# A change to a kernel

A Trainium2 kernel in Tile for eight cores. Each change is traced through the code before it is run; then its result is given, and at the end why.

## The inputs

From the reference program:

~~~python
D_MODEL = 1024
BATCH = 1
SEQ = 2048
DEPTH = 1
D_MIX = D_MODEL
D_CONV = D_MIX // 2
CONV_GROUPS = 8
CONV_WIDTH = 3
D_DELTA = D_MIX - D_CONV
DN_HEADS = 4
DN_HEAD_DIM = D_DELTA // DN_HEADS
DN_CONV_WIDTH = 4
DN_CHUNK = 64
N_GROUPS = 4
EXPERTS_PER_GROUP = 8
N_EXPERTS = N_GROUPS * EXPERTS_PER_GROUP
TOP_K = 2
D_EXPERT = D_MODEL // 4
MOE_BLOCK = 128
LN_EPS = 1e-5
RMS_EPS = 1e-6
DEEP_ALPHA = (2 * DEPTH) ** 0.25
DEEP_BETA = (8 * DEPTH) ** -0.25
IN_SPLITS = [D_CONV, D_CONV, D_CONV, 3 * D_DELTA, D_DELTA, DN_HEADS, DN_HEADS]
D_IN = sum(IN_SPLITS)
kernel_name = "hymba_conv_gdn_hiermoe_deepnorm_adaln"
_drawn_inputs = setup_float32
def setup_float32(seed: int = 0) -> dict:
    key = jax.random.key(0)
    ks = jax.random.split(key, 24)
    f32 = jnp.float32
    nrm = lambda k, shape, s: jax.random.normal(k, shape, f32) * s
    dt = jnp.exp(jax.random.uniform(ks[10], (DEPTH, DN_HEADS), f32, math.log(1e-3), math.log(1e-1)))
    return {
        "x": nrm(ks[0], (BATCH, SEQ, D_MODEL), 1.0),
        "c": nrm(ks[1], (BATCH, D_MODEL), 1.0),
        "w_ada": nrm(ks[2], (DEPTH, D_MODEL, 6 * D_MODEL), D_MODEL ** -0.5),
        "b_ada": nrm(ks[3], (DEPTH, 6 * D_MODEL), 0.01),
        "w_in": nrm(ks[4], (DEPTH, D_MODEL, D_IN), D_MODEL ** -0.5),
        "conv_w": nrm(ks[5], (DEPTH, CONV_WIDTH, D_CONV), CONV_WIDTH ** -0.5),
        "conv_norm_w": 1.0 + nrm(ks[6], (DEPTH, D_CONV), 0.01),
        "dn_conv_w": nrm(ks[7], (DEPTH, DN_CONV_WIDTH, 3 * D_DELTA), DN_CONV_WIDTH ** -0.5),
        "dn_A_log": jnp.log(jax.random.uniform(ks[8], (DEPTH, DN_HEADS), f32, 1.0, 16.0)),
        "dn_dt_bias": dt + jnp.log(-jnp.expm1(-dt)),
        "dn_norm_w": 1.0 + nrm(ks[9], (DEPTH, DN_HEAD_DIM), 0.01),
        "w_out": nrm(ks[11], (DEPTH, D_MIX, D_MODEL), D_MIX ** -0.5 * DEEP_BETA),
        "ln1_g": 1.0 + nrm(ks[12], (DEPTH, D_MODEL), 0.01),
        "ln1_b": nrm(ks[13], (DEPTH, D_MODEL), 0.01),
        "w_grp": nrm(ks[14], (DEPTH, D_MODEL, N_GROUPS), D_MODEL ** -0.5),
        "b_grp": nrm(ks[15], (DEPTH, N_GROUPS), 0.01),
        "w_exp": nrm(ks[16], (DEPTH, D_MODEL, N_EXPERTS), D_MODEL ** -0.5),
        "b_exp": nrm(ks[17], (DEPTH, N_EXPERTS), 0.01),
        "w_gate": nrm(ks[18], (DEPTH, N_EXPERTS, D_MODEL, D_EXPERT), D_MODEL ** -0.5),
        "w_up": nrm(ks[19], (DEPTH, N_EXPERTS, D_MODEL, D_EXPERT), D_MODEL ** -0.5),
        "w_down": nrm(ks[20], (DEPTH, N_EXPERTS, D_EXPERT, D_MODEL), D_EXPERT ** -0.5 * DEEP_BETA),
        "ln2_g": 1.0 + nrm(ks[21], (DEPTH, D_MODEL), 0.01),
        "ln2_b": nrm(ks[22], (DEPTH, D_MODEL), 0.01),
    }
def setup_float32(seed=0):
    import zlib
    import numpy as np
    out = dict(_drawn_inputs(seed))
    spreads = {}
    factors = {'b_ada': 3.171,
     'conv_norm_w': 8.0,
     'dn_norm_w': 8.0,
     'ln1_g': 3.837,
     'ln1_b': 3.66,
     'b_grp': 33.462,
     'b_exp': 8.0,
     'ln2_g': 30.684,
     'ln2_b': 31.103}
    for name, (base, spread) in spreads.items():
        noise = np.random.default_rng([zlib.crc32(name.encode()), seed]).standard_normal(out[name].shape)
        drawn = base * np.exp(spread * noise) if base else spread * noise
        out[name] = __import__('jax').numpy.asarray(drawn.astype(out[name].dtype))
    for name, factor in factors.items():
        out[name] = (out[name] * factor).astype(out[name].dtype)
    return out
def setup_inputs():
    return {k: jnp.asarray(v).astype(jnp.bfloat16) for k, v in setup_float32(0).items()}
~~~

## The kernel

This version passes the check below. Parts that the changes do not touch are left out, as marked.

~~~python
import numpy as np
from concourse import mybir
import concourse.bass as bass
from concourse.libnrt import CoreAddress, get_dma_mask_from_physical, logical_to_physical_core_id
F32, F16, BF, FR = mybir.dt.float32, mybir.dt.float16, mybir.dt.bfloat16, mybir.dt.float32r
ALU, ACT = mybir.AluOpType, mybir.ActivationFunctionType
G8 = [list(range(8))]
CAP = 48
ALPHA = 2.0 ** 0.25
LN_EPS, RMS_EPS = 1e-5, 1e-6
def input_shard_spec():
    return {}
# ... lines 13 to 23 left out
def kernel(tc, ins, outs):
# ... lines 25 to 30 left out
    V, S, G, T = nc.vector, nc.scalar, nc.gpsimd, nc.tensor
    def mm(o, l, r, start=True, stop=True):
        return T.matmul(o, l, r, start=start, stop=stop)
    def rsqrt(o, i, eps, tmp, scale=1.0):
        S.activation(tmp, i, ACT.Ln, bias=eps, scale=scale)
        S.activation(o, tmp, ACT.Exp, scale=-0.5)
    def silu(o, p, th, pc):
        V.tensor_scalar(pc, p, -40.0, None, ALU.max)
        S.activation(th, pc, ACT.Exp, scale=-1.0)
        S.activation(th, th, ACT.Ln, bias=1.0)
        S.activation(th, th, ACT.Exp, scale=-1.0)
# ... lines 42 to 44 left out
    with top:
        per = top.enter_context(tc.sbuf_pool(name="persist", bufs=1))
        S.preload_act_table_set("natural_log_exp_and_others")
        epst = per.tile([128, 3], F32, name="epst")
        V.memset(epst[:, 2:3], LN_EPS / ALPHA ** 2)
# ... lines 50 to 54 left out
        ident, triu = K16[:, 0:128], K16[:, 128:256]
        blk64 = K16[:, 9 * 128:1280]
        ident32, triu32 = K32[:, 0:128], K32[:, 128:256]
        identb = per.tile([128, 128], BF, name="identb")
        ones32 = per.tile([128, 128], F32, name="ones32")
        onesb = per.tile([128, 128], FR, name="onesb")
        modT = per.tile([128, 8, 6], F32, name="modT")
        modT48 = modT[:].rearrange("p r i -> p (r i)")
        prm = per.tile([128, 128], F32, name="prm")
        prmB = per.tile([128, 37], F32, name="prmB")
        xt = per.tile([128, 2, 1024], BF, name="xt")
        wo16 = per.tile([128, 8, 1024], F16, name="wo16", tag="wo16")
        wt = [per.tile([128, 6144], BF, name=f"wt{g}", tag=f"wt{g}") for g in range(4)]
        wr = per.tile([128, 8, 36], BF, name="wr")
        yT = per.tile([128, 8, 256], F16, name="yT")
        psp = top.enter_context(tc.psum_pool(name="ps", bufs=1))
        pmx = []
        with tc.manual_schedule(engines={mybir.EngineType.SP, mybir.EngineType.PE, mybir.EngineType.Pool}), tc.sbuf_pool(name="ph1", bufs=1) as p1, tc.sbuf_pool(name="wk", bufs=2) as wk:
            cnt = [0, 0, 5]
            def ps(dt=F32, n=512):
                cnt[0] += 1
                if cnt[0] % cnt[2] == 4:
                    return psp.tile([128, n], dt, name="ps", tag="pq3", bufs=1)
                return psp.tile([128, n], dt, name="ps", tag="ps", bufs=4)
            def pf(dt=F32, n=512):
                cnt[1] += 1
                return psp.tile([128, n], dt, name="pf", tag=f"pq{cnt[1] % 3}", bufs=1)
            prow = p1.tile([128, 128], BF, name="prow")
            prowB = p1.tile([37, 128], BF, name="prowB")
            crow = p1.tile([8, 128], BF, name="crow")
            browA = p1.tile([2, 128], BF, name="browA")
            browB = p1.tile([4, 128], BF, name="browB")
            wadaA = p1.tile([128, 8, 256], BF, name="wadaA", tag="hT")
            wadaB = p1.tile([128, 8, 512], BF, name="wadaB", tag="vkuw")
            xh = p1.tile([3, 1024], BF, name="xh", tag="Lm")
            wz = p1.tile([128, 8, 520], BF, name="wz")
            alog = p1.tile([128, 2, 4], BF, name="alog")
# ... lines 92 to 97 left out
            rows = 0
            prow_at = {}
            for nm, r in (("conv_w", 12), ("dn_conv_w", 48)):
                ap = ins[nm][0].rearrange("t (m p) -> (t m) p", p=128)
                prow_at[nm] = rows
                nc.sync.dma_start(out=prow[rows:rows + r, :], in_=ap)
                rows += r
# ... lines 105 to 119 left out
            for i, nm in enumerate(("dn_A_log", "dn_dt_bias")):
                nc.sync.dma_start(out=alog[:, i, :], in_=ins[nm][0:1, :].to_broadcast([128, 4]))
            V.memset(ones32[:], 1.0)
            V.tensor_copy(onesb[:], ones32[:])
            V.tensor_copy(identb[:], ident)
# ... lines 125 to 128 left out
            mm(pc[:, 0:8], crow[:], ident[0:8, 0:8])
            silu(cs[:, 0], pc[:, 0:8], cs[:, 0], cs[:, 1])
            V.tensor_copy(cT, cs[:, 0])
            V.tensor_tensor(cl, cs[:, 0], cT, ALU.subtract)
# ... lines 133 to 147 left out
            V.tensor_copy(modT48[:, 0:16], mA)
# ... lines 149 to 165 left out
            brb = p1.tile([1, 36], BF, name="brb")
# ... lines 167 to 171 left out
            mm(pp[:, 0:rows], prow[0:rows, :], identb[0:rows, 0:rows])
            V.tensor_copy(prm[:, 0:rows], pp[:, 0:rows])
            at = prow_at
            diagc = p1.tile([128, 12, 128], BF, name="diagc")
            dgq, dgk, dgv = [p1.tile([128, 16, 128], BF, name=n, tag=n) for n in ("dgq", "dgk", "dgv")]
            def build(eng, d, col):
# ... lines 178 to 181 left out
                else:
                    S.activation(d, identb[:], ACT.Copy, scale=prm[:, col:col + 1])
# ... lines 184 to 191 left out
            V.tensor_scalar_add(s1p[:], modT48[:, 8:16], 1.0)
            pxh = ps(BF, 1024)
# ... lines 194 to 196 left out
            for q in range(2):
                p = pf(BF, 1024)
# ... lines 199 to 204 left out
            V.tensor_tensor(hh[:, :, 0:3], pxh_v, s1p[:].unsqueeze(2).to_broadcast([128, 8, 3]), ALU.mult)
            V.tensor_tensor(hh[:, :, 0:3], hh[:, :, 0:3], modT48[:, 0:8].unsqueeze(2).to_broadcast([128, 8, 3]), ALU.add)
            V.tensor_scalar_mul(hT[:, :, 1:4], hh[:, :, 0:3], hm[:, 0:1])
            for k in range(8):
                src = px[k // 4][:, (k % 4) * 256:(k % 4) * 256 + 256]
                if k % 3 == 2:
                    S.activation(hT[:, k, 4:260], src, ACT.Identity, bias=modT48[:, k:k + 1], scale=s1p[:, k:k + 1])
                else:
                    V.tensor_scalar(hT[:, k, 4:260], src, s1p[:, k:k + 1], modT48[:, k:k + 1], ALU.mult, ALU.add)
# ... lines 214 to 232 left out
            decT16 = p1.tile([128, 4, 2, 128], F16, name="decT16")
            erow = p1.tile([128, 4, 256], F16, name="erow")
            def gates1():
                V.tensor_copy(dtb[:], alog[:, 1, :])
                V.tensor_tensor(sa[:], ba[:, :, 4:8], dtb[:].unsqueeze(1).to_broadcast([128, 2, 4]), ALU.add)
                V.tensor_scalar(sb_[:], sa[:], -1.0, None, ALU.mult)
                V.tensor_tensor(sb_[:], sb_[:], sa[:], ALU.min)
                S.activation(sb_[:], sb_[:], ACT.Exp)
                S.activation(sb_[:], sb_[:], ACT.Ln, bias=1.0)
                S.activation(aexp[:], alog[:, 0, :], ACT.Exp)
                V.scalar_tensor_tensor(sg[:], sa[:], 0.0, sb_[:], ALU.max, ALU.add)
                V.scalar_tensor_tensor(sg[:], sg[:], -1.0, aexp[:].unsqueeze(1).to_broadcast([128, 2, 4]), ALU.mult, ALU.mult)
                V.tensor_scalar(lnb[:], ba[:, :, 0:4], -40.0, None, ALU.max)
                S.activation(lnb[:], lnb[:], ACT.Exp, scale=-1.0)
                S.activation(lnb[:], lnb[:], ACT.Ln, bias=1.0)
                S.activation(beta[:], lnb[:], ACT.Exp, scale=-1.0)
                V.tensor_scalar(lnb[:], lnb[:], -1.0, None, ALU.mult)
            def gates2():
# ... lines 251 to 257 left out
                S.activation(egc[:], gc[:], ACT.Exp)
                S.activation(eend[:], ge[:], ACT.Exp)
                V.tensor_copy(eIe[:].rearrange("p (h c) -> p c h", c=2), eend[:])
                V.tensor_scalar(ngc[:], gc[:], -1.0, None, ALU.mult)
                V.tensor_tensor(ekend[:], ge[:], gc[:], ALU.subtract)
                S.activation(ekend[:], ekend[:], ACT.Exp)
                V.tensor_tensor(scw[:], beta[:], egc[:], ALU.mult)
            def decay_rows(hp):
                pr = ps()
                for h2 in range(2):
                    for c in range(2):
                        mm(pr[:, (h2 * 2 + c) * 128:(h2 * 2 + c + 1) * 128], sg[:, c, hp * 2 + h2:hp * 2 + h2 + 1].to_broadcast([128, 128]), triu32)
                return pr
            def decays(hp):
                pr = decay_rows(hp)
                dec = wk.tile([128, 2, 2, 128], F32, name="dec", tag="th", bufs=5)
                for h2 in range(2):
                    for c in range(2):
                        V.tensor_scalar(dec[:, h2, c], pr[:, (h2 * 2 + c) * 128:(h2 * 2 + c + 1) * 128], gc[:, c, hp * 2 + h2:hp * 2 + h2 + 1], 0.0, ALU.subtract, ALU.max)
                for h2 in range(2):
                    for c in range(2):
                        S.activation(dec16[:, hp * 2 + h2, c], dec[:, h2, c], ACT.Exp, scale=-1.0, bias=lnb[:, c, hp * 2 + h2:hp * 2 + h2 + 1])
            def decays_t(hp):
                pr = decay_rows(hp)
                decT = wk.tile([128, 2, 2, 128], F32, name="decT", tag="th", bufs=5)
                for h2 in range(2):
                    for c in range(2):
                        V.tensor_scalar(decT[:, h2, c], pr[:, (h2 * 2 + c) * 128:(h2 * 2 + c + 1) * 128], gc[:, c, hp * 2 + h2:hp * 2 + h2 + 1], 0.0, ALU.subtract, ALU.min)
                sl = slice(hp * 2, hp * 2 + 2)
                S.activation(erow[:, sl].rearrange("p h t -> p (h t)"), pr[:], ACT.Exp)
                S.activation(decT16[:, sl], decT[:], ACT.Exp)
                G.tensor_tensor(decT16[:, sl].rearrange("p h c t -> p (h c) t"), decT16[:, sl].rearrange("p h c t -> p (h c) t"),
                                triu.unsqueeze(1).to_broadcast([128, 4, 128]), ALU.mult)
            raws = {}
            def proj(col0, hp):
                raw = wk.tile([128, 2, 260], F16, name="raw", bufs=4)
                for i in range(2):
                    p = ps()
                    inproj(p[:, 0:259], col0 + (hp * 2 + i) * 128)
                    S.copy(raw[:, i, 1:260], p[:, 0:259])
                raws[col0, hp] = raw
            def taps(col0, dg, dst, hp):
                raw = raws[col0, hp]
                pcv = ps()
                for i in range(2):
                    m = hp * 2 + i
                    for tap in range(4):
                        mm(pcv[:, i * 256:i * 256 + 256], dg[:, tap * 4 + m, :], raw[:, i, 1 + tap:257 + tap], tap == 0, tap == 3)
                th = wk.tile([128, 512], F32, name="th", tag="th", bufs=5)
                pc = wk.tile([128, 512], F32, name="pc", tag="th", bufs=5)
# ... lines 308 to 312 left out
            def l2sq(dst, hp):
                f = dst[:, hp * 2:hp * 2 + 2].rearrange("p h t -> p (h t)")
                sq = wk.tile([128, 512], FR, name="sq")
                V.tensor_tensor(sq[:], f, f, ALU.mult)
                sqs[hp] = sq
            def l2n(dst, hp, cst):
# ... lines 319 to 321 left out
                rs = wk.tile([128, 512], F32, name="rs", tag="th", bufs=5)
                lt = wk.tile([128, 512], F32, name="lt", tag="th", bufs=5)
# ... lines 324 to 341 left out
            def prep_vk(hp):
                pv = ps(F16, 1024)
                for i in range(4):
                    h, c = hp * 2 + i // 2, i % 2
                    T.transpose(pv[:, i * 128:i * 128 + 128], vT[:, h, c * 128:c * 128 + 128], ident)
                    T.transpose(pv[:, 512 + i * 128:640 + i * 128], kT[:, h, c * 128:c * 128 + 128], ident)
                units = [(i, hp * 2 + i // 2, i % 2, hp * 4 + i, pv[:, 512 + i * 128:640 + i * 128]) for i in range(4)]
                for i, h, c, u, kps in units:
                    S.activation(vkb[:, u, 0:128], pv[:, i * 128:i * 128 + 128], ACT.Copy, scale=beta[:, c, h:h + 1])
                    S.activation(vkb[:, u, 128:256], kps, ACT.Copy, scale=scw[:, c, h:h + 1])
                for i, h, c, u, kps in units:
                    V.tensor_scalar(ke[:, u, :], kps, ekend[:, c, h:h + 1], None, ALU.mult)
            def prep_qk(hp):
# ... lines 355 to 358 left out
                V.tensor_tensor(qkT[:, hp * 4:hp * 4 + 4].rearrange("p a b -> p (a b)"), p[:], flat(decT16, hp), ALU.mult)
# ... lines 360 to 362 left out
            wrg = per.tile([128, 8, 36], F32, name="wrg")
            rbias = per.tile([36, 1], F32, name="rbias")
# ... lines 365 to 370 left out
            def load_expert(j):
                wexp[j] = per.tile([128, 6144], BF, name=f"wexp{j}", tag=f"wt{j}")
# ... lines 373 to 376 left out
            def zblock(m):
                pz = pf()
                yield from ginproj(pz[:, 0:259], 3072 + m * 128)
                th = wk.tile([128, 512], F32, name="thz")
                silu(zz[:, m, :], pz[:, 3:259], th[:, 0:256], th[:, 256:512])
            def modB_send():
                ppB = pf()
                mm(ppB[:, 0:37], prowB[:], identb[0:37, 0:37])
                V.tensor_copy(prmB[:], ppB[:, 0:37])
# ... lines 386 to 390 left out
            blkb = p1.tile([128, 128], FR, name="blkb")
            wr32 = p1.tile([128, 8, 36], F32, name="wr32")
            def modB_use():
                V.tensor_copy(modT48[:, 16:48], mB)
                g1v = per.tile([128, 8], F32, name="g1v")
                V.tensor_scalar_mul(g1v[:], modT48[:, 16:24], 1.0 / ALPHA)
                g1h = per.tile([128, 2, 8], F16, name="g1h")
                V.tensor_copy(g1h[:, 0], g1v[:])
                V.tensor_tensor(g1h[:, 1], g1v[:], g1h[:, 0], ALU.subtract)
                for hf in range(2):
                    p = pf()
                    for k in range(4):
                        for t in range(2):
                            mm(p[:, k * 128:k * 128 + 128], g1h[:, t, hf * 4 + k:hf * 4 + k + 1].to_broadcast([128, 128]), ident, t == 0, t == 1)
                    S.copy(g1r[:, hf * 512:hf * 512 + 512], p[:])
                    yield
                lg, lb = prmB[:, 0:8], prmB[:, 8:16]
                s2p = per.tile([128, 8], F32, name="s2p")
                V.tensor_scalar_add(s2p[:], modT48[:, 32:40], 1.0)
                V.tensor_tensor(G2[:], lg, s2p[:], ALU.mult)
                V.tensor_tensor(B2[:], lb, s2p[:], ALU.mult)
                V.tensor_tensor(B2[:], B2[:], modT48[:, 24:32], ALU.add)
                V.tensor_copy(blkb[:], blk64)
            def fold(k):
                w_out = wk.tile([128, 1024], BF, name="w_out")
                nc.sync.dma_start(out=w_out[:], in_=ins["w_out"][0, k * 128:k * 128 + 128])
                G.tensor_tensor(wo16[:, k], w_out[:], g1r[:], ALU.mult)
            def router_w():
                V.tensor_copy(wr32[:], wr[:])
                V.tensor_tensor(wrg[:], wr32[:], G2[:].unsqueeze(2).to_broadcast([128, 8, 36]), ALU.mult)
# ... lines 421 to 426 left out
                V.tensor_copy(rbias[:], pb[0:36, 0:1])
            def convblock(m):
# ... lines 429 to 435 left out
                S.copy(csb[:, 1:260], pC[:, 0:259])
                yield from ginproj(pU[:, 0:259], 1024 + m * 128)
                tcu = wk.tile([128, 260], F16, name="tcu")
                V.tensor_tensor(tcu[:, 1:260], csb[:, 1:260], pU[:, 0:259], ALU.mult)
                pBg = pf()
                yield from ginproj(pBg[:, 0:259], m * 128)
                bsb = wk.tile([128, 256], F32, name="bsb")
                S.copy(bsb[:], pBg[:, 3:259])
                pcv = pf()
                for tap in range(3):
                    mm(pcv[:, 0:256], diagc[:, tap * 4 + m, :], tcu[:, 2 + tap:258 + tap], tap == 0, tap == 2)
                V.tensor_tensor(y1[:, i, :], bsb[:], pcv[:, 0:256], ALU.mult)
# ... lines 448 to 454 stand in the diff
                mm(p[:], blkb[:], sq[:])
                rs = wk.tile([128, 512], F32, name="rsc", tag="thz")
                lt = wk.tile([128, 512], F32, name="ltc", tag="thz")
                rsqrt(rs[:], p[:], epst[:, 0:1], lt[:])
                for i in range(2):
                    m = mp * 2 + i
                    V.scalar_tensor_tensor(yT[:, m, :], y1[:, i, :], prmB[:, 32 + m:33 + m], rs[:, i * 256:i * 256 + 256], ALU.mult, ALU.mult)
            def outproj_conv():
                cnt[2] = 1
                pmx.extend(psp.tile([128, 512], F32, name=f"pq{i}", tag=f"pq{i}", bufs=1) for i in range(4))
                for c in range(2):
                    for hf in range(2):
                        mm(pmx[c * 2 + hf][:], identb[:], xt[:, c, hf * 512:hf * 512 + 512], True, False)
                yield
                for ks in ((0, 1), (2, 3)):
                    for c in range(2):
                        for k in ks:
                            for hf in range(2):
                                mm(pmx[c * 2 + hf][:], yT[:, k, c * 128:c * 128 + 128], wo16[:, k, hf * 512:hf * 512 + 512], False, False)
# ... lines 474 to 497 left out
            def fill(n):
                for _ in range(n):
                    next(fl, None)
# ... lines 501 to 521 left out
            slots = [
                lambda: taps(Q0, dgq, qT, 0),
                lambda: (taps(Q0, dgq, qT, 1), proj(V0, 0), fill(1)),
                lambda: (fill(1), proj(V0, 1)),
                lambda: (l2sq(qT, 0), taps(V0, dgv, vT, 0)),
                lambda: (fill(2), l2sq(qT, 1)),
                lambda: (l2n(qT, 0, QS), taps(V0, dgv, vT, 1)),
                lambda: (fill(2), l2n(qT, 1, QS)),
                lambda: (fill(1), decays_t(0), load_expert(1)),
                lambda: (fill(2), prep_vk(0)),
                lambda: (fill(1), decays_t(1)),
                lambda: (fill(2), prep_vk(1)),
                lambda: (fill(1), prep_qk(0)),
                lambda: (fill(1), prep_qk(1)),
# ... lines 536 to 539 left out
            idb = ident.unsqueeze(1).to_broadcast([128, 4, 128])
            Lbs = {}
            def mask_l(lv):
                for hp in range(2):
                    Lb = wk.tile([128, 4, 128], F16, name="Lb", bufs=8)
                    mk = K16[:, (2 + lv) * 128:(3 + lv) * 128].unsqueeze(1).to_broadcast([128, 4, 128])
# ... lines 546 to 550 left out
            for lv in range(7):
# ... lines 552 to 554 left out
                if lv == 3:
                    Ie = p1.tile([128, 4, 2, 128], F16, name="Ie", tag="dec16")
                    for hp in range(2):
                        G.tensor_tensor(Ie[:, hp * 2:hp * 2 + 2].rearrange("p h c t -> p (h c) t"), ident.unsqueeze(1).to_broadcast([128, 4, 128]),
                                        eIe[:, hp * 4:hp * 4 + 4].unsqueeze(2).to_broadcast([128, 4, 128]), ALU.mult)
                for hp in range(2):
                    Lb = Lbs[lv, hp]
                    pz = ps()
                    for i in range(4):
                        mm(pz[:, i * 128:i * 128 + 128], Lb[:, i], ident if lv == 0 else Uc[hp][:, i])
                    if lv == 0:
                        Un = wk.tile([128, 4, 128], F16, name=f"U{hp}", bufs=2)
                        Tn = wk.tile([128, 4, 128], F16, name=f"T{hp}", bufs=2)
                        V.tensor_tensor(Un[:], pz[:].rearrange("p (a b) -> p a b", a=4), idb, ALU.add)
                        V.tensor_tensor(Tn[:], Lb[:], idb, ALU.add)
                        Tc[hp], Uc[hp] = Tn, Un
                    else:
                        Z = wk.tile([128, 4, 128], F16, name="Z", bufs=3)
                        S.copy(Z[:].rearrange("p a b -> p (a b)"), pz[:])
# ... lines 574 to 578 left out
                for hp in range(2):
                    Z = Zs[hp]
                    Un = wk.tile([128, 4, 128], F16, name=f"U{hp}", bufs=2)
                    Tn = wk.tile([128, 4, 128], F16, name=f"T{hp}", bufs=2) if lv < 6 else None
# ... lines 583 to 585 left out
                    V.tensor_tensor(Un[:].rearrange("p a b -> p (a b)"), pu[:], Uc[hp][:].rearrange("p a b -> p (a b)"), ALU.add)
                    if lv < 6:
                        pt = ps()
                        for i in range(4):
                            o = pt[:, i * 128:i * 128 + 128]
                            mm(o, Z[:, i], Tc[hp][:, i], True, hp == 0)
                            if hp:
                                mm(o, ident, Tc[hp][:, i], False, True)
                        if hp:
                            S.copy(Tn[:].rearrange("p a b -> p (a b)"), pt[:])
                        else:
                            V.tensor_tensor(Tn[:].rearrange("p a b -> p (a b)"), pt[:], Tc[hp][:].rearrange("p a b -> p (a b)"), ALU.add)
                    Tc[hp], Uc[hp] = Tn, Un
                slots[2 * lv + 1]()
            for hp in range(2):
                for q in range(2):
# ... lines 602 to 604 left out
                    (S.copy if q else V.tensor_copy)(uw[:, hp * 4 + q * 2:hp * 4 + q * 2 + 2].rearrange("p a b -> p (a b)"), p[:])
            AT = p1.tile([128, 8, 128], F16, name="AT")
            A0 = p1.tile([128, 4, 128], F16, name="A0")
            Bm = p1.tile([128, 8, 128], F16, name="Bm")
            for hp in range(2):
                pa = ps()
                pb = [ps(), ps()]
                for i in range(4):
                    u = hp * 4 + i
                    mm(pa[:, i * 128:i * 128 + 128], uw[:, u, 128:256], ke[:, u, :])
                    mm(pb[i // 2][:, (i % 2) * 256:(i % 2) * 256 + 256], ke[:, u, :], uw[:, u, :])
                V.tensor_tensor(AT[:, hp * 4:hp * 4 + 4].rearrange("p a b -> p (a b)"), flat(Ie, hp), pa[:], ALU.subtract)
                for q in range(2):
                    V.tensor_tensor(A0[:, hp * 2 + q], Ie[:, hp * 2 + q, 0], pb[q][:, 128:256], ALU.subtract)
                    S.copy(Bm[:, hp * 4 + q * 2:hp * 4 + q * 2 + 2], pb[q][:].rearrange("p (c t) -> p c t", c=2)[:, :, 0:128])
# ... lines 620 to 626 stand in the diff
                mm(pA[:, h * 128:h * 128 + 128], A0[:, h], AT[:, h * 2 + 1])
                o = pB[:, h * 128:h * 128 + 128]
                mm(o, AT[:, h * 2 + 1], Bm[:, h * 2], True, False)
                mm(o, ident, Bm[:, h * 2 + 1], False, True)
            V.tensor_copy(ex[:, :, 0, 0:128], pA[:].rearrange("p (h t) -> p h t", h=4))
            S.copy(ex[:, :, 1, 0:128], pA[:].rearrange("p (h t) -> p h t", h=4))
            V.tensor_copy(ex[:, :, :, 128:192], pB[:].rearrange("p (h a t) -> p h a t", h=4, a=2))
            with tc.collective(replica_groups=G8, shared_outs=[exr[:]], sems=1) as cc:
                inc = cc.remote_dma_broadcast_einops(exr[:], ex[:].rearrange("p h a t -> p (h a) t"), remote_sem=cc.sems[0], rearrange="R p S t -> S p R t")
                cc.wait_inc(cc.sems[0], inc, acquire=[exr[:]])
            GT = p1.tile([128, 8, 128], F16, name="GT", tag="Lm")
            for hp in range(2):
                p = ps()
                for i in range(4):
                    u = hp * 4 + i
                    mm(p[:, i * 128:i * 128 + 128], uw[:, u, 128:256], qkT[:, u, :])
                V.tensor_tensor(GT[:, hp * 4:hp * 4 + 4].rearrange("p a b -> p (a b)"), erow[:, hp * 2:hp * 2 + 2].rearrange("p h t -> p (h t)"), p[:], ALU.subtract)
            fill(8)
            V.memset(Ssc[:, 0], 0.0)
            V.tensor_copy(Ssc[:, 1], exr[:, 0, 128:192])
            for r in range(1, 7):
                p = ps()
                mm(p[:, 0:64], exr[:, r, 0:128], Ssc[:, r])
                V.tensor_tensor(Ssc[:, r + 1], p[:, 0:64], exr[:, r, 128:192], ALU.add)
                fill(1)
# ... lines 652 to 669 stand in the diff
                for i in range(4):
                    h, c = hp * 2 + i // 2, i % 2
# ... lines 672 to 678 stand in the diff
                sqo.append(sq)
            fill(2)
            for hp in range(2):
                p = ps()
                mm(p[:], ones128[:], sqo[hp][:])
                rs = wk.tile([128, 512], F32, name="rs32", tag="th", bufs=5)
                lt = wk.tile([128, 512], F32, name="lt", tag="th", bufs=5)
                rsqrt(rs[:], p[:], epst[:, 0:1], lt[:])
                t1 = wk.tile([128, 512], F32, name="t1", tag="th", bufs=5)
                V.scalar_tensor_tensor(t1[:], pos[hp][:], prmB[:, 36:37], rs[:], ALU.mult, ALU.mult)
                V.tensor_tensor(yT[:, 4 + hp * 2:6 + hp * 2].rearrange("p h t -> p (h t)"), t1[:], zz[:, hp * 2:hp * 2 + 2].rearrange("p h t -> p (h t)"), ALU.mult)
                fill(1)
            fill(100)
# ... lines 692 to 694 left out
def moe(tc, nc, ins, out, per, mm, E):
    V, S, G, T = nc.vector, nc.scalar, nc.gpsimd, nc.tensor
    yT, wo16, xt, prmB, modT48, rsqrt, silu, epst, ident, ident32, identb, ones32 = [E[n] for n in ("yT", "wo16", "xt", "prmB", "modT48", "rsqrt", "silu", "epst", "ident", "ident32", "identb", "ones32")]
    G2, B2, wrg, rbias, wexp, K16, pmx, psp = [E[n] for n in ("G2", "B2", "wrg", "rbias", "wexp", "K16", "pmx", "psp")]
# ... lines 699 to 701 left out
    IT = CAP // 16
    NS = 8 * CAP
    AX = mybir.AxisListType
    with tc.manual_schedule(engines={mybir.EngineType.PE}), tc.sbuf_pool(name="m1", bufs=1) as p1, tc.sbuf_pool(name="mw", bufs=2) as wk:
        def ps(dt=F32, n=512):
            return psp.tile([128, n], dt, name="ps", tag="ps", bufs=4)
        def pq(i):
            return psp.tile([128, 512], F32, name=f"pq{i}", tag=f"pq{i}", bufs=1)
        n16 = p1.tile([128, 2, 1024], F16, name="n16")
        nTs = p1.tile([128, 2, 8, 128], F32, name="nTs")
        gts = p1.tile([128, 2, 32], F32, name="gts")
        msk = p1.tile([128, 2, 32], F16, name="msk")
        for c in range(2):
# ... lines 715 to 721 stand in the diff
            for hf in range(2):
                V.bn_stats(st[:, hf], pm[hf][:])
            mv = wk.tile([128, 2], F32, name="mv")
            V.bn_aggr(mv[:], st[:].rearrange("p a b -> p (a b)"))
            rstd = wk.tile([128, 1], F32, name="rstd")
            rsqrt(rstd[:], mv[:, 1:2], epst[:, 2:3], rstd[:])
# ... lines 728 to 734 stand in the diff
                pt = ps()
                for k in range(4):
# ... lines 737 to 748 stand in the diff
        lo = p1.tile([128, 2, 36], F32, name="lo")
# ... lines 750 to 763 stand in the diff
        lmf = lm[:].rearrange("p c g e -> p c (g e)")
        V.tensor_tensor(msk[:], lmf, m8[:, :, 1:2].to_broadcast([128, 2, 32]), ALU.is_ge)
        pcu = ps()
        mm(pcu[:, 0:32], triu, msk[:, 0])
        mm(pcu[:, 32:64], triu, msk[:, 1], True, False)
        mm(pcu[:, 32:64], ones16, msk[:, 0], False, True)
        pos = p1.tile([128, 2, 32], F16, name="pos")
        V.tensor_tensor(pos[:].rearrange("p c e -> p (c e)"), pcu[:, 0:64], msk[:].rearrange("p c e -> p (c e)"), ALU.mult)
        posv = pos[:].rearrange("p c (s j) -> p (c s) j", j=4)
        OHa = p1.tile([128, 4, 16, CAP], F16, name="OHa", tag="OH")
        OH = [OHa[:, j] for j in range(4)]
        rxa = p1.tile([128, 4, 8, 8, CAP], F16, name="rxa", tag="rx")
        rx = [rxa[:, j] for j in range(4)]
        yra = per.tile([128, 2, IT, 1024], F16, name="yra", tag="wo16")
        yrb = p1.tile([128, 2, IT, 1024], F16, name="yrb")
# ... lines 779 to 787 stand in the diff
            V.tensor_tensor(OH[j], posv[:, :, j:j + 1].to_broadcast([128, 16, CAP]), iota.unsqueeze(1).to_broadcast([128, 16, CAP]), ALU.is_equal)
            sx = wk.tile([128, 8, 8, CAP], F16, name="sx")
            for k in range(8):
                p = ps()
                for c in range(2):
                    mm(p[:, 0:NS], n16[:, c, k * 128:k * 128 + 128], OH[j][:, c * 8:c * 8 + 8].rearrange("p s a -> p (s a)"), c == 0, c == 1)
                pv = p[:, 0:NS].rearrange("p (s a) -> p s a", a=CAP)
                if k % 2:
                    S.activation(sx[:, :, k, :], pv, ACT.Identity, bias=B2[:, k:k + 1], scale=G2[:, k:k + 1])
                else:
                    V.tensor_scalar(sx[:, :, k, :], pv, G2[:, k:k + 1], B2[:, k:k + 1], ALU.mult, ALU.add)
            with tc.collective(replica_groups=G8, shared_outs=[rx[j]], sems=1) as cc:
                i0 = cc.remote_dma_broadcast_einops(rx[j], sx[:], remote_sem=cc.sems[0], rearrange="R p S k a -> S p R k a")
                cc.wait_inc(cc.sems[0], i0, acquire=[rx[j]])
# ... lines 802 to 808 left out
                    mm(pu[:, 0:NS], wexp[j][:, 2048 + k * 256 + f * 128:2048 + k * 256 + f * 128 + 128], rx[j][:, :, k, :], k == 0, k == 7)
                th = wk.tile([128, NS], F32, name="th2")
                pcl = wk.tile([128, NS], F16, name="pcl")
                silu(th[:], pg[:, 0:NS], th[:], pcl[:])
                V.tensor_tensor(hid[:, f].rearrange("p i s a -> p s i a"), th[:].rearrange("p (s i a) -> p s i a", s=8, i=IT), pu[:, 0:NS].rearrange("p (s i a) -> p s i a", s=8, i=IT), ALU.mult)
            return hid
        def down(j, hid):
            ys = wk.tile([128, IT, 1024], F16, name="ys")
            for i in range(IT):
                for hf in range(2):
# ... lines 819 to 829 stand in the diff
            V.tensor_tensor(d2[:], m8[:, :, 1], m8[:, :, 0], ALU.subtract)
            S.activation(d2[:], d2[:], ACT.Exp)
            V.tensor_scalar_add(d2[:], d2[:], 1.0)
            V.tensor_tensor(d2[:], d2[:], eg_[:], ALU.mult)
            V.reciprocal(d2[:], d2[:])
            de = wk.tile([128, 2, 32], F32, name="de")
            V.tensor_tensor(de[:], lmf, m8[:, :, 0:1].to_broadcast([128, 2, 32]), ALU.subtract)
            S.activation(de[:], de[:], ACT.Exp)
            V.tensor_tensor(gts[:], msk[:], d2[:].unsqueeze(2).to_broadcast([128, 2, 32]), ALU.mult)
            V.tensor_tensor(gts[:], gts[:], de[:], ALU.mult)
# ... lines 840 to 843 left out
            pov = ps()
            mm(pov[:, 0:1], ones32[:], ovc[:])
            V.tensor_copy(ovi[:], pov[:, 0:1])
        def ptgate(j):
            gtv = gts[:].rearrange("p c (s j) -> p (c s) j", j=4)
            GO = wk.tile([128, IT, 16, 16], F16, name="GO")
            for i in range(IT):
                G.tensor_tensor(GO[:, i], OH[j][:, :, i * 16:i * 16 + 16], gtv[:, :, j:j + 1].to_broadcast([128, 16, 16]), ALU.mult)
            pt = ps(F16, 1024)
            for i in range(IT):
# ... lines 854 to 872 stand in the diff
        pacc = [pq(i) for i in range(4)]
        def combine(j, cs):
            for c in cs:
                for hf in range(2):
                    for i in range(IT):
                        mm(pacc[c * 2 + hf][:], PT[:, j, i, c * 128:c * 128 + 128], yr[j][:, i, hf * 512:hf * 512 + 512], j + i == 0, j == 3 and i == IT - 1)
# ... lines 879 to 887 stand in the diff
        down(1, h1)
        h2 = expert(2)
        for j in range(4):
            ptgate(j)
        down(2, h2)
        h3 = expert(3)
        combine(0, (0, 1))
        down(3, h3)
        combine(1, (0, 1))
        combine(2, (0, 1))
        nov = nc.values_load(ovi[0:1, 0:1], min_val=0, max_val=128)
        with tc.If(nov > 0):
            hT2 = p1.tile([128, 8, 256], F16, name="hT2", tag="OH")
            for k in range(8):
                V.tensor_scalar(hT2[:, k].rearrange("p (c t) -> p c t", c=2), nTs[:, :, k, :], G2[:, k:k + 1], B2[:, k:k + 1], ALU.mult, ALU.add)
            with tc.For_i(0, 32, 1) as e:
                we = p1.tile([128, 6144], BF, name="we", tag="rx")
# ... lines 905 to 908 left out
                V.tensor_copy(gcol[:].unsqueeze(2), lft[:, :, bass.ds(e, 1)])
# ... lines 910 to 920 left out
                for c in range(2):
                    for hf in range(2):
                        p = ps()
                        for f in range(2):
                            o = 4096 + f * 1024 + hf * 512
                            mm(p[:], hid[:, f, c * 128:c * 128 + 128], we[:, o:o + 512], f == 0, f == 1)
                        tf = wk.tile([128, 512], F32, name="tf", bufs=1)
                        sl = slice(hf * 512, hf * 512 + 512)
                        V.scalar_tensor_tensor(tf[:], p[:], gcol[:, c:c + 1], g2r[:, sl], ALU.mult, ALU.mult)
                        V.tensor_tensor(acc[:, c, sl], acc[:, c, sl], tf[:], ALU.add)
        ob = p1.tile([128, 2, 1024], BF, name="ob")
# ... lines 932 to 945 stand in the diff
            rsqrt(rstd[:], mv[:, 1:2], epst[:, 1:2], rstd[:])
            nmr = wk.tile([128, 1], F32, name="nmr")
            V.scalar_tensor_tensor(nmr[:], mv[:, 0:1], -1.0, rstd[:], ALU.mult, ALU.mult)
# ... lines 949 to 957 stand in the diff
                    base = arm.logical - arm.logical % 8
                    phys = [logical_to_physical_core_id(base + r, arm.node_id_4) for r in range(8)]
                    masks = [get_dma_mask_from_physical(ph, phys[0]) for ph in phys]
                    me = arm.logical % 8
                    peer = CoreAddress.from_physical(phys[0])
                    cc.remote_dma(oall[me // 2][:, me % 2, c], ob[:, c], remote_sem=cc.sems[c], pid=peer.pnc, routing_id=peer.rid, dma_engine_mask=masks[me])
                    if me == 0:
# ... lines 965 to 968 stand in the diff
~~~

## The check

Each version is built for the chip and then run in the instruction-level simulator with its race detector on. The run must end, and the outputs must be finite and agree with the reference within bounds. A version can fail by a data race, a semaphore race, a deadlock, NaN or inf, wrong values, a read of memory that it has not written, or a refusal by the build. The simulator fills memory that was never written with NaN and refuses most reads of bytes that still belong to an earlier tile. Tile gives a tile its slot at its first write; tiles of one tag take their slots in the order in which the code first writes them, while other ready work may be reordered; a deadlock over slots is found when the kernel is built. The race detector takes semaphore waits and drains, with what follows from them, as order. Queue order serves between TensorE's matmuls and transposes, except in the row-tile case below; on another engine it does not order a compute instruction's write after an earlier compute instruction's read, whatever the distance. It also counts as data races, when nothing orders them, two engines on one PSUM bank and 32-partition quadrant, reads included; two matmuls from different row tiles of one tiling mode into one bank and quadrant; and two Pool instructions in which different Q7 cores both read or both write the same 16 partitions, the cores being counted from each operand's start partition. A wait on an engine's compute instruction covers its earlier compute instructions. Most reads of SBUF or PSUM bytes last written under another tensor's name are refused, padding included.

## Change 1, to the kernel above

~~~diff
--- before.py
+++ after.py
@@ -448,7 +448,7 @@
                 yield
             def convnorm(mp):
                 y1 = y1s[mp]
-                sq = wk.tile([128, 512], FR, name="sq")
+                sq = wk.tile([128, 512], FR, name="sqc", tag="thz")
                 y1f = y1[:].rearrange("p a b -> p (a b)")
                 S.activation(sq[:], y1f, ACT.Square)
                 p = pf()
@@ -620,7 +620,7 @@
             ex = p1.tile([128, 4, 2, 192], F16, name="ex", tag="dgk")
             exr = p1.tile([128, 8, 192], F16, name="exr", tag="dgq")
             Ssc = p1.tile([128, 8, 64], F16, name="Ssc")
-            Sin = p1.tile([128, 2, 4, 128], F16, name="Sin", tag="decT16")
+            Sin = p1.tile([128, 4, 128], F16, name="Sin", tag="decT16")
             S0 = p1.tile([128, 8, 64], F16, name="S0")
             pA, pB = ps(), ps()
             for h in range(4):
@@ -652,18 +652,17 @@
             with tc.collective(replica_groups=G8, shared_outs=[S0[:]], sems=1) as cc:
                 inc = cc.remote_dma_broadcast_einops(S0[:], Ssc[:], remote_sem=cc.sems[0], rearrange="R p S t -> S p R t")
                 cc.wait_inc(cc.sems[0], inc, acquire=[S0[:]])
-            fill(11)
-            S.copy(Sin[:, 0].rearrange("p h t -> p (h t)"), S0[:].rearrange("p r t -> p (r t)"))
-            fill(1)
+            fill(10)
+            S0h = S0[:].rearrange("p (h a) t -> p h (a t)", a=2)
             p = ps()
             for h in range(4):
                 o = p[:, h * 128:h * 128 + 128]
                 mm(o, ident, Bm[:, h * 2], True, False)
-                mm(o, AT[:, h * 2], Sin[:, 0, h], False, True)
-            S.copy(Sin[:, 1].rearrange("p h t -> p (h t)"), p[:])
+                mm(o, AT[:, h * 2], S0h[:, h], False, True)
+            S.copy(Sin[:].rearrange("p h t -> p (h t)"), p[:])
             ones128 = p1.tile([128, 128], FR, name="ones128")
             V.tensor_scalar_mul(ones128[:], ones32[:], 1.0 / 128.0)
-            fill(1)
+            fill(2)
             pos, sqo = [], []
             for hp in range(2):
                 po = ps()
@@ -672,7 +671,7 @@
                     u = hp * 4 + i
                     o = po[:, i * 128:i * 128 + 128]
                     mm(o, uw[:, u, 0:128], qkT[:, u, :], True, False)
-                    mm(o, Sin[:, c, h, :], GT[:, u, :], False, True)
+                    mm(o, Sin[:, h] if c else S0h[:, h], GT[:, u, :], False, True)
                 sq = wk.tile([128, 512], FR, name="sq")
                 S.activation(sq[:], po[:], ACT.Square)
                 pos.append(po)
@@ -715,7 +714,23 @@
             for k in range(4, 8):
                 for hf in range(2):
                     mm(pmx[c * 2 + hf][:], yT[:, k, c * 128:c * 128 + 128], wo16[:, k, hf * 512:hf * 512 + 512], False, k == 7)
-        n32s = []
+        lT = p1.tile([36, 256], F32, name="lT")
+        rowt = p1.tile([128, 3, 1024], F16, name="rows")
+        rowsb = p1.tile([128, 2, 1024], BF, name="rowsb")
+        ag, ab, g2r, l2g, l2b = [rowt[:, j] for j in range(3)] + [rowsb[:, j] for j in range(2)]
+        vec = p1.tile([128, 5, 8], F16, name="vec")
+        V.tensor_scalar_mul(vec[:, 0], prmB[:, 0:8], ALPHA)
+        V.tensor_scalar_mul(vec[:, 1], prmB[:, 8:16], ALPHA)
+        V.tensor_copy(vec[:, 2], modT48[:, 40:48])
+        V.tensor_copy(vec[:, 3], prmB[:, 16:24])
+        V.tensor_copy(vec[:, 4], prmB[:, 24:32])
+        def row_mm(js):
+            for j in js:
+                for hf in range(2):
+                    p = ps()
+                    for k in range(4):
+                        mm(p[:, k * 128:k * 128 + 128], vec[:, j, hf * 4 + k:hf * 4 + k + 1].to_broadcast([128, 128]), ident)
+                    S.copy((rowt[:, j] if j < 3 else rowsb[:, j - 3])[:, hf * 512:hf * 512 + 512], p[:])
         for c in range(2):
             pm = pmx[c * 2:c * 2 + 2]
             st = wk.tile([128, 2, 6], F32, name="st")
@@ -728,7 +743,10 @@
             nmr = wk.tile([128, 1], F32, name="nmr")
             V.scalar_tensor_tensor(nmr[:], mv[:, 0:1], -1.0, rstd[:], ALU.mult, ALU.mult)
             n32 = wk.tile([128, 1024], F32, name="n32", tag="t", bufs=2)
-            V.tensor_scalar(n32[:, 0:512], pm[0][:], mv[:, 0:1], rstd[:, 0:1], ALU.subtract, ALU.mult)
+            if c:
+                V.tensor_scalar(n32[:, 0:512], pm[0][:], mv[:, 0:1], rstd[:, 0:1], ALU.subtract, ALU.mult)
+            else:
+                S.activation(n32[:, 0:512], pm[0][:], ACT.Identity, bias=nmr[:, 0:1], scale=rstd[:, 0:1])
             S.activation(n32[:, 512:1024], pm[1][:], ACT.Identity, bias=nmr[:, 0:1], scale=rstd[:, 0:1])
             nT = nTs[:, c]
             for q in range(2):
@@ -737,12 +755,14 @@
                     T.transpose(pt[:, k * 128:k * 128 + 128], n32[:, (q * 4 + k) * 128:(q * 4 + k) * 128 + 128], ident32)
                 (S.copy if q else V.tensor_copy)(nT[:, 4 * q:4 * q + 4].rearrange("p k t -> p (k t)"), pt[:])
             G.tensor_copy(n16[:, c], n32[:])
-        plT = ps()
-        for k in range(8):
-            for c in range(2):
-                mm(plT[0:36, c * 128:c * 128 + 128], wrg[:, k], nTs[:, c, k], k == 0 and c == 0, k == 7 and c == 1)
-        lT = wk.tile([36, 256], F32, name="lT")
-        V.tensor_scalar(lT[:], plT[0:36, 0:256], rbias[:, 0:1], None, ALU.add)
+            if c == 0:
+                row_mm(range(0, 2))
+            plT = ps()
+            for k in range(8):
+                mm(plT[0:36, 0:128], wrg[:, k], nTs[:, c, k], k == 0, k == 7)
+            V.tensor_scalar(lT[:, c * 128:c * 128 + 128], plT[0:36, 0:128], rbias[:, 0:1], None, ALU.add)
+            if c == 0:
+                row_mm(range(2, 5))
         pl = ps()
         for c in range(2):
             T.transpose(pl[:, c * 36:c * 36 + 36], lT[:, c * 128:c * 128 + 128], ident32[0:36, 0:36])
@@ -750,14 +770,11 @@
         V.tensor_copy(lo[:].rearrange("p c e -> p (c e)"), pl[:, 0:72])
         gm = wk.tile([128, 2], F32, name="gm")
         V.reduce_max(gm[:], lo[:, :, 0:4], axis=AX.X)
-        dg = wk.tile([128, 2, 4], F32, name="dg")
-        V.tensor_tensor(dg[:], lo[:, :, 0:4], gm[:].unsqueeze(2).to_broadcast([128, 2, 4]), ALU.subtract)
-        eg = wk.tile([128, 2, 4], F32, name="eg")
-        S.activation(eg[:], dg[:], ACT.Exp)
         pen = wk.tile([128, 2, 4], F32, name="pen")
-        V.tensor_scalar(pen[:], dg[:], 0.0, -1e30, ALU.is_lt, ALU.mult)
+        V.tensor_tensor(pen[:], lo[:, :, 0:4], gm[:].unsqueeze(2).to_broadcast([128, 2, 4]), ALU.is_lt)
         lm = wk.tile([128, 2, 4, 8], F32, name="lm")
-        V.tensor_tensor(lm[:], lo[:, :, 4:36].rearrange("p c (g e) -> p c g e", g=4), pen[:].unsqueeze(3).to_broadcast([128, 2, 4, 8]), ALU.add)
+        for c in range(2):
+            V.scalar_tensor_tensor(lm[:, c], pen[:, c].unsqueeze(2).to_broadcast([128, 4, 8]), -1e30, lo[:, c, 4:36].rearrange("p (g e) -> p g e", g=4), ALU.mult, ALU.add)
         m8 = wk.tile([128, 2, 8], F32, name="m8")
         for c in range(2):
             V.max(m8[:, c], lm[:, c].rearrange("p g e -> p (g e)"))
@@ -779,9 +796,6 @@
         yr = [(yra, yrb)[j // 2][:, j % 2] for j in range(4)]
         PT = p1.tile([128, 4, IT, 256], F16, name="PT")
         acc = p1.tile([128, 2, 1024], F16, name="acc")
-        rowt = p1.tile([128, 3, 1024], F16, name="rows")
-        rowsb = p1.tile([128, 2, 1024], BF, name="rowsb")
-        ag, ab, g2r, l2g, l2b = [rowt[:, j] for j in range(3)] + [rowsb[:, j] for j in range(2)]
         lft = p1.tile([128, 2, 32], F32, name="lft")
         ovi = p1.tile([128, 1], mybir.dt.int32, name="ovi")
         def dispatch(j):
@@ -819,11 +833,15 @@
                     p = ps()
                     for f in range(2):
                         mm(p[:], hid[:, f, i].rearrange("p s a -> p (s a)"), wexp[j][:, 4096 + f * 1024 + hf * 512:4096 + f * 1024 + hf * 512 + 512], f == 0, f == 1)
-                    (S.copy if hf else V.tensor_copy)(ys[:, i, hf * 512:hf * 512 + 512], p[:])
+                    V.tensor_tensor(ys[:, i, hf * 512:hf * 512 + 512], p[:], g2r[:, hf * 512:hf * 512 + 512], ALU.mult)
             with tc.collective(replica_groups=G8, shared_outs=[yr[j]], sems=1) as cc:
                 i0 = cc.remote_dma_broadcast_einops(yr[j], ys[:], remote_sem=cc.sems[0], rearrange="R (S a) i f -> S (R a) i f", sizes={"a": 16, "S": 8, "R": 8})
                 cc.wait_inc(cc.sems[0], i0, acquire=[yr[j]])
         def gates():
+            dg = wk.tile([128, 2, 4], F32, name="dg")
+            V.tensor_tensor(dg[:], lo[:, :, 0:4], gm[:].unsqueeze(2).to_broadcast([128, 2, 4]), ALU.subtract)
+            eg = wk.tile([128, 2, 4], F32, name="eg")
+            S.activation(eg[:], dg[:], ACT.Exp)
             eg_ = wk.tile([128, 2], F32, name="gs")
             V.reduce_sum(eg_[:], eg[:], axis=AX.X)
             d2 = wk.tile([128, 2], F32, name="d2")
@@ -854,19 +872,7 @@
                 for c in range(2):
                     T.transpose(pt[:, i * 256 + c * 128:i * 256 + c * 128 + 128], GO[:, i, c * 8:c * 8 + 8].rearrange("p s a -> p (s a)"), ident)
             S.copy(PT[:, j].rearrange("p i t -> p (i t)"), pt[:, 0:IT * 256])
-        def rows():
-            vec = p1.tile([128, 5, 8], F16, name="vec")
-            V.tensor_scalar_mul(vec[:, 0], prmB[:, 0:8], ALPHA)
-            V.tensor_scalar_mul(vec[:, 1], prmB[:, 8:16], ALPHA)
-            V.tensor_copy(vec[:, 2], modT48[:, 40:48])
-            V.tensor_copy(vec[:, 3], prmB[:, 16:24])
-            V.tensor_copy(vec[:, 4], prmB[:, 24:32])
-            for j in range(5):
-                for hf in range(2):
-                    p = ps()
-                    for k in range(4):
-                        mm(p[:, k * 128:k * 128 + 128], vec[:, j, hf * 4 + k:hf * 4 + k + 1].to_broadcast([128, 128]), ident)
-                    S.copy((rowt[:, j] if j < 3 else rowsb[:, j - 3])[:, hf * 512:hf * 512 + 512], p[:])
+        def residual():
             for c in range(2):
                 V.tensor_tensor(acc[:, c], n16[:, c], ag, ALU.mult)
                 V.tensor_tensor(acc[:, c], acc[:, c], ab, ALU.add)
@@ -879,9 +885,9 @@
         dispatch(0)
         dispatch(1)
         gates()
-        rows()
+        dispatch(2)
+        residual()
         h0 = expert(0)
-        dispatch(2)
         down(0, h0)
         h1 = expert(1)
         dispatch(3)
@@ -932,14 +938,14 @@
         oall = [per.tile([128, 2, 2, 1024], BF, name=f"oall{q}", tag=f"wt{q}") for q in range(4)]
         rank = nc.partition_id()
         for c in range(2):
+            for hf in range(2):
+                mm(pacc[c * 2 + hf][:], ident, acc[:, c, hf * 512:hf * 512 + 512], False, False)
+        for c in range(2):
             combine(3, (c,))
+        for c in range(2):
             st = wk.tile([128, 2, 6], F32, name="st")
-            t = wk.tile([128, 1024], F32, name="t", bufs=2)
             for hf in range(2):
-                sl = slice(hf * 512, hf * 512 + 512)
-                V.tensor_tensor(t[:, sl], pacc[c * 2 + hf][:], g2r[:, sl], ALU.mult)
-                V.tensor_tensor(t[:, sl], t[:, sl], acc[:, c, sl], ALU.add)
-                V.bn_stats(st[:, hf], t[:, sl])
+                V.bn_stats(st[:, hf], pacc[c * 2 + hf][:])
             mv = wk.tile([128, 2], F32, name="mv")
             V.bn_aggr(mv[:], st[:].rearrange("p a b -> p (a b)"))
             rstd = wk.tile([128, 1], F32, name="rstd")
@@ -949,9 +955,11 @@
             t16 = wk.tile([128, 1024], F16, name="t16", tag="sx")
             for hf in range(2):
                 sl = slice(hf * 512, hf * 512 + 512)
-                S.activation(t16[:, sl], t[:, sl], ACT.Identity, bias=nmr[:, 0:1], scale=rstd[:, 0:1])
+                S.activation(t16[:, sl], pacc[c * 2 + hf][:], ACT.Identity, bias=nmr[:, 0:1], scale=rstd[:, 0:1])
                 V.tensor_tensor(t16[:, sl], t16[:, sl], l2g[:, sl], ALU.mult)
                 V.tensor_tensor(ob[:, c, sl], t16[:, sl], l2b[:, sl], ALU.add)
+            with tc.If(rank == 0):
+                nc.sync.dma_start(out=out[0, c * 128:c * 128 + 128, :], in_=ob[:, c])
         with tc.collective(replica_groups=G8, shared_outs=[o[:] for o in oall], sems=2) as cc:
             for c in range(2):
                 for arm in tc.SwitchCoreId([mybir.EngineType.Pool], n=128):
@@ -965,4 +973,5 @@
                         cc.wait_inc(cc.sems[c], sum(bin(m).count("1") for m in masks), acquire=[o[:, :, c] for o in oall])
                 with tc.If(rank == 0):
                     for q in range(4):
-                        nc.sync.dma_start(out=out[0].rearrange("(r c p) f -> p r c f", r=8, p=128)[:, 2 * q:2 * q + 2, c], in_=oall[q][:, :, c])
+                        lo_ = 1 if q == 0 else 0
+                        nc.sync.dma_start(out=out[0].rearrange("(r c p) f -> p r c f", r=8, p=128)[:, 2 * q + lo_:2 * q + 2, c], in_=oall[q][:, lo_:2, c])
~~~

### Trace

1. The diff in order.
 - `convnorm`: the `sq` tile becomes `sqc` under tag `thz` (2 slots of 2 KiB).
 - `Sin` shrinks to `[128, 4, 128]`, tag `decT16`. S0 is now read by PE through `S0h`. The fills become 10 and 2.
 - `moe` head: `lT`, `rowt`, `rowsb` and `vec` are allocated early in `m1`. `row_mm` takes PSUM tag `ps`.
 - The c=0 half of `n32` moves to ScalarE. The router matmul is done per c.
 - `pen` and `lm` are rewritten. `dg` and `eg` move into `gates`.
 - `down` multiplies by `g2r`. `rows` becomes `residual`. `dispatch(2)` moves up.
 - Tail: `acc` enters `pacc` through `ident`. Statistics and normalisation read PSUM.
 - Core 0 stores its own rows from `ob`, and the gathered store skips them.

2. Tag `thz` in `convnorm`. Three tiles now use two slots: is there a slot deadlock? First writes run: `sqc` by `ACT.Square`, then inside `rsqrt` `lt` by Ln, then `rs` by Exp. `sqc` takes slot 0 and `lt` slot 1. `rs` needs slot 0 again, which is free once `mm(p[:], blkb[:], sq[:])` has read it. Ln reads `p`, so that matmul has finished before Ln and before Exp. The next user of the tag waits for `lt` (read by Exp) and `rs` (read by the two `scalar_tensor_tensor`), neither of which needs a third tile. `zblock` allocates `th` after its last yield. FR and F32 elements are both 4 bytes, and each tile is fully written under its own name. No cycle.

3. Tag `sq` afterwards. `sqo` holds both slots across `fill(2)`. Had `convnorm` run there with the old tag, its third `sq` would have waited on the ones128 matmul that PE issues later. With `thz` that wait is gone.

4. The fills. Before the `pos` loop there were 11+1+1 = 13 after S0, now 10+2 = 12. The window between the `po` tiles and their release thus covers generator steps 13 and 14 instead of 14 and 15. Could a `po` sit in `pq3` while `outproj_conv` starts in that window and writes `pmx[3]`? PE would then wait for a `po` whose reader needs a later PE matmul. That needs `cnt[0] % 5 == 4` at a `po` and the start of `outproj_conv` exactly there. The list of generators behind `fl` and several `ps()` calls are left out, so neither number can be formed. If the start lies at step 14 both versions have it in the window; only a start at step 13 is new. No printed line shows it; a residual risk.

5. `S0h`. S0 is `[128, 8, 64]`; `"p (h a) t -> p h (a t)"` with a=2 gives for h=3 elements 384..511, the 128 contiguous ones that `Sin[:, 0, 3]` held after the old flat copy. It is F16, in SBUF, a legal stationary operand. Who orders the PE read? `cc.wait_inc(..., acquire=[S0[:]])` marks S0 as written by the arrival, and Tile orders the readers of that tile after it. On Pool, the send and wait precede any fold from `fill(10)`, so the arrival depends on no later PE work. `Sin` is written from `p` before c=1 reads `Sin[:, h]`; c=0 reads `S0h[:, h]`. Its 1 KiB fits the 2 KiB `decT16` slot, whose last reader is `prep_qk`. Values are the same.

6. `row_mm` moved forward. `vec` comes from `prmB` (columns 0..31) and `modT48[:, 40:48]`, written in phase 1 by `modB_send` and `modB_use`. `row_mm(range(0, 2))` takes four `ps` tiles, `range(2, 5)` six; each is emptied by `S.copy`, which depends on nothing after it, so four slots rotate. Within one bank the four matmuls use start=True on disjoint columns; a later start clears bits and not data, and nothing accumulates. All five rows are written before `residual`, `down` or the tail reads them. Space: `lT` leaves two 1 KiB slots in `wk` for one in `p1`, so the total does not grow.

7. c=0 normalisation on ScalarE: `bias=nmr`, `scale=rstd` gives (x − mean)·rstd, the same as the VectorE form. `nmr` is written just before. The `bn_stats` reads of both banks precede through `rstd`, so no two engines meet in one bank.

8. Router logits. Each c has its own `plT` bank with start at k=0 and stop at k=7. It reads `nTs[:, c, k]`, which both q copies have filled. `lT[:, c * 128:...]` receives 36×128 twice, so the 256 columns are written before the transposes. c=1 does not need anything issued after it.

9. Mask. `lo < gm` is 1 exactly where `dg < 0` was, and `pen * -1e30 + lo` equals the former sum. Shapes: `pen[:, c].unsqueeze(2)` to `[128, 4, 8]`, `lo` 32 columns as 4×8, `lm[:, c]` `[128, 4, 8]`. All inputs start at partition 0, so the quadrant warning for two SBUF inputs is not met. `gm` and `lo` have no second allocation before `gates()` reads them.

10. `dispatch(2)` before `expert(0)`. `sx` has two slots, so the third waits until the first send has been read out. That send needs no PE instruction after `dispatch(0)`, and `rx[2]`, `OH[2]` are separate parts of their tiles. All cores issue the same order 0, 1, 2, `down(0)`, 3. No cycle closes.

11. `down`: one PSUM input and one SBUF input on VectorE, output F16 in SBUF. The Trainium skill's PSUM page allows at most one tensor input from PSUM, which this keeps. Scaling by feature commutes with `PT` mixing tokens, so the sum over PT·(y·g2) replaces (sum over PT·y)·g2. The overflow branch multiplies by `g2r` itself and adds to `acc`, so nothing is scaled twice.

12. Tail accumulation. For each of the four `pacc` banks: `combine(0)` starts at `j + i == 0`; j=0 and i=1, 2, then j=1, 2 add; the `If` uses `ps` banks only; `mm(pacc..., ident, acc..., False, False)` adds; `combine(3)` adds and stops at i=2. Does another start clear the bits? By the Trainium skill's PSUM page a first matmul clears only its own bank, and no start hits `pq0..3` in between. `acc` is complete after the branch and Tile orders PE after its VectorE writes. F16 times F16 identity is exact.

13. PSUM reads in the tail. For c=0: `bn_stats` of banks 0 and 1, `bn_aggr`, `rsqrt`, `nmr`, then ScalarE on the same banks; the chain through `rstd` orders them. PE has finished `combine(3)` on both c. c=1 uses banks 2 and 3. 512 columns each, as `st[:, hf]` expects.

14. Output rows. Row = 256·r + 128·c + p. Core 0 stores rows 0..127, then 128..255 from `ob[:, c]`. For q=0 `lo_`=1 gives r=1 alone against `oall[0][:, 1:2, c]`; q=3 gives r=6, 7. All 2048 rows appear once. The sends still include me=0 and `sum(bin(m).count("1") for m in masks)` still counts all eight, so the wait matches. `ob[:, c]` is only read by the two transfers, and its VectorE writes precede in Tile's order. `lo_` does not overwrite `lo`.

15. Weighing: no certain fault is found. The slot question of step 4 is the only open place, a build-time deadlock if it exists. The riskiest new access is `acc` added into an open `pacc` group after the branch, closed by `False, False` with no start in that bank between `combine(0)` and `combine(3)`. The forecast is a pass.

Verdict before the run: it passes the check (chance of passing: 83 in 100).

### Result

The version passed the check.

## Why change 1 passed

A near version deadlocked:

~~~text
concourse.bass_interp.DeadlockException: Deadlock detected!
Tile sq_1592 (needed by I-1593, InstActivation from kernel.py::453) is waiting for a slot of tag 'sq' (without tag= or offset=, a tile's tag is its name) of pool 'wk' (bufs=2); all of that tag's slots are held by sq_1579, sq_1590.
If the tiles on a line above must be live at the same time, raise bufs= for their tag or give some of them another tag.
Core 0, ins I-1595, InstMatmult from kernel.py::33 deadlocked waiting for instruction I-1593, InstActivation from kernel.py::453 to complete in instruction I-1595
[cut]
~~~

From that version to this one:

~~~diff
--- before.py
+++ after.py
@@ -449,5 +449,5 @@
             def convnorm(mp):
                 y1 = y1s[mp]
-                sq = wk.tile([128, 512], FR, name="sq")
+                sq = wk.tile([128, 512], FR, name="sqc", tag="thz")
                 y1f = y1[:].rearrange("p a b -> p (a b)")
                 S.activation(sq[:], y1f, ACT.Square)
~~~

The version holds because `convnorm` no longer draws on tag `sq`. The output loop writes two `sq` tiles, appends both to `sqo`, and then runs `fill(2)`. Their only release is `mm(p[:], ones128[:], sqo[hp][:])`, which PE issues after that fill. With `wk` at bufs=2, both slots of `sq` are held throughout the window.

The near version differs in one line, `sq = wk.tile([128, 512], FR, name="sq")`. Its message says sq_1592, needed by the activation in `convnorm`, waits while sq_1579 and sq_1590 hold all slots; these are the two `sqo` tiles, the only `sq` tiles whose reader PE issues after this point. A PE matmul, `mm(p[:], blkb[:], sq[:])`, waits for that activation. PE follows program order under `tc.manual_schedule`, so the ones128 matmuls behind it cannot free a slot. So a `convnorm` does run in this window.

With `name="sqc", tag="thz"` the Square takes a slot whose earlier holders are released by work issued before it. The third `thz` tile, `rs`, reuses the slot of `sqc`, which is free once the blkb matmul has read it. The deciding rule, bufs slots per tag held until the last reader, comes from the message and the code.

On a chip. No chip run of this version is shown, and a pass in the simulator leaves that open.

The trace in hindsight. The forecast was right, and step 3 decided it: both slots held by `sqo` across `fill(2)`, with the wait "gone" under `thz`. The near run settles what that step left conditional: a `convnorm` does fall in the window. Step 2 rightly closed the new tag's own rotation. Step 15 ranked `acc` in the open `pacc` group as "the riskiest new access" and called step 4 "the only open place"; the riskiest place was the slot tag of step 3. Step 4's doubt about `pq3` rested on the left-out generators; the pass settles it for this build. Its fill counts, 13 and 12, recount correctly, but its window stops one step short: `pos[1]` and `sqo[1]` are still held across the `fill(1)` after hp=0, so step 15 (16 before) belongs to it as well. Step 5 counts a wait on Pool that does not exist: `cc.wait_inc` executes nothing there, and this core's later accesses to `S0` wait for the count. Step 13 says PE has finished `combine(3)` on both c, but the c=0 reads wait only for banks 0 and 1; the banks differ, so no harm follows. Step 15 calls the `pacc` group closed by `False, False`; that matmul leaves it open, and `combine(3)` closes it, as step 12 says. Step 10 names no line that frees `sx`, but its order matches the code.

To carry over. When a helper generator is moved against the main stream by changed fill counts, list the tags whose slots the main stream holds across each fill, and check that nothing the fill runs first-writes a tile of those tags before the PE instruction that releases them.
